# A change to a kernel

A Trainium2 kernel in raw Bass. Each change is traced through the code before it is run; then its result is given, and at the end why.

## The inputs

From the reference program:

~~~python
D_MODEL = 1024
BATCH = 1
SEQ = 256
DEPTH = 1
GRID_W = 64
CTX_LEN = 256
HGRN_HEADS = 4
HGRN_DK = 128
HGRN_DV = 128
HGRN_WIDTH = HGRN_HEADS * HGRN_DK
HGRN_CHUNK = 64
SGU_GROUPS = 4
SGU_CHUNK = 128
SGU_WIDTH = 512
SGU_GROUP_DIM = SGU_WIDTH // SGU_GROUPS
ROWS_PER_SGU_CHUNK = SGU_CHUNK // GRID_W
N_EXPERTS = 16
EXPERT_FF = 2048
CAPACITY_FACTOR = 2
N_MOD = 6
EPS = 1e-6
IN_COLS = 5 * HGRN_WIDTH + 2 * SGU_WIDTH + 2 * D_MODEL
GLA_HEADS = 4
GLA_DK = 128
GLA_DV = 256
GLA_KW = GLA_HEADS * GLA_DK
GLA_VW = GLA_HEADS * GLA_DV
GATE_RANK = 16
GATE_NORMALIZER = 16.0
GLA_CHUNK = 64
CONV_WIDTH = 1024
CONV_GROUPS = 8
CONV_K = 3
PLE_DIM = 256
SPLITS = [GLA_KW, GLA_KW, GLA_VW, GLA_VW, GATE_RANK,
          CONV_WIDTH, CONV_WIDTH, CONV_WIDTH, CONV_WIDTH,
          D_MODEL, D_MODEL]
IN_COLS_2 = sum(SPLITS)
_drawn_inputs = setup_inputs
def setup_inputs(seed=0):
    out = dict(first_inputs(seed))
    for name, value in second_inputs(seed + 1).items():
        if name != "x":
            out[name + "_2"] = value
    return out
def setup_inputs(seed=0):
    import zlib
    import numpy as np
    out = dict(_drawn_inputs(seed))
    spreads = {}
    factors = {'ctx': 7.957,
     'c_ctx': 7.812,
     'norm_ffn_w': 3.087,
     'hgrn_lb_logits': 6.969,
     'hgrn_norm_w': 5.081,
     'sgu_norm_w': 5.005,
     'sgu_b': 5.274,
     'b_merge_2': 8.0,
     'b_gk_2': 8.0,
     'gla_norm_g_2': 4.485,
     'norm_ple_g_2': 22.341}
    for name, (base, spread) in spreads.items():
        noise = np.random.default_rng([zlib.crc32(name.encode()), seed]).standard_normal(out[name].shape)
        drawn = base * np.exp(spread * noise) if base else spread * noise
        out[name] = __import__('jax').numpy.asarray(drawn.astype(out[name].dtype))
    for name, factor in factors.items():
        out[name] = (out[name] * factor).astype(out[name].dtype)
    return out
~~~

## The kernel

This version passes the check below. Parts that the changes do not touch are left out, as marked.

~~~python
from contextlib import ExitStack
import numpy as np
import concourse.bass as bass
from concourse import mybir
F32 = mybir.dt.float32
U8 = mybir.dt.uint8
FR = mybir.dt.float32r
ALU = mybir.AluOpType
ACT = mybir.ActivationFunctionType
AX = mybir.AxisListType.X
T = 256
D = 1024
NE = 16
EPS = 1e-6
SLOT = 2048
BASE, MORE, AUX = 5, 14, 6
# ... lines 17 to 30 left out
    def name(self, *event):
        self.value[event] = self.n
        return self.sem, self.step
    def at(self, *event):
        return self.sem, self.value[event] if self.counted else self.step
# ... lines 36 to 38 left out
    def matmul(self, *args, **kw):
        return self
# ... lines 41 to 43 left out
def program(nc, a, out):
    ctx = ExitStack()
    with ctx:
        names = []
        def signal(name, step=1):
            names.append(Signal(ctx.enter_context(nc.semaphore(name)), step))
            return names[-1]
# ... lines 51 to 54 left out
        def put(name, n, at=None, dtype=F32):
# ... lines 56 to 60 left out
        def both(name, n, at=None):
# ... lines 62 to 65 left out
        v2 = lambda x: x.rearrange("p (i n) -> p i n", i=2)
        flat = lambda x: x.rearrange("p h t -> p (h t)")
        pair = lambda x, hh: flat(x[:, 2 * hh:2 * hh + 2, :])
        B = [ctx.enter_context(nc.psum_tensor(f"B{i}", [128, 512], F32))[:, :] for i in range(8)]
# ... lines 70 to 133 left out
        for i, at in enumerate((XC_at, wtok_at, u_at, pt_at, HTh_at, HTh_at + SLOT)):
# ... lines 135 to 147 left out
        Gt = put("gt", 256)
        sgm = put("sgm", 512)
        YE = put("ye", 1024)
        hid, hidT = put("hid", 512), put("hidT", 512)
# ... lines 152 to 195 left out
        TILES, NO = [], {}
# ... lines 197 to 214 left out
        SECOND = len(TILES)
        for key, c0, count in (("q2", 0, 2), ("k2", 512, 2), ("v2", 1024, 4), ("cc", 4112, 4), ("xo", 5136, 4), ("cb", 3088, 4),
                               ("zc", 6160, 4), ("zo", 2048, 4), ("ga", 7184, 4), ("gc", 8208, 4)):
            (wide_tiles if key == "v2" else tiles)(key, a["w_in2"], c0, count)
# ... lines 219 to 224 left out
        def tile_slot(n):
            return (n - SECOND) % BASE if n >= SECOND else n % BASE if n else BASE - 1
        def raw(n):
            return slots[tile_slot(n)][:, 0:TILES[n][1] * TILES[n][2]]
        def lo_(n):
            return slots_r[tile_slot(n)][:, 0:TILES[n][1] * TILES[n][2]]
        def hi_(n):
            return (WH[n % 3] if n < SECOND else WH2[(n - SECOND) % 3])[:, 0:TILES[n][1] * TILES[n][2]]
# ... lines 233 to 244 left out
        EXTRA = BASE + MORE + AUX
        APART = EXTRA + 2
        LOADS = [(2 * i, 2, r) for i, r in enumerate((zone_at(2), zone_at(4), EXTRA, zone_at(0), zone_at(6), 0, 2, zone_at(8), zone_at(10), APART,
                                                      zone_at(2), zone_at(4), zone_at(0), zone_at(6)))]
        for t in range(28, 24 * NE, 4):
            r = zone_at(8) if t == 24 * NE - 4 else (0, zone_at(8), zone_at(0), zone_at(4))[(t - 28) // 4 % 4]
            LOADS += [(t, 2, r), (t + 2, 2, r + 2)] if t < 36 or t >= 24 * NE - 8 else [(t, 4, r)]
        load_of = {t: load for load in LOADS for t in range(load[0], load[0] + load[1])}
        tile_page = lambda t: load_of[t][2]
        homes = {(n, r): put(("pair" if n == 2 else "four") + str(r), n * SLOT, page(17) if r == EXTRA else slots_at + r * SLOT if r < BASE else page(r - BASE))
                 for _, n, r in LOADS if r != APART}
        apart = (slots[4], put("apart", SLOT, page(15)))
        def tile_at_page(t):
            t0, n, r = load_of[t]
            return apart[t - t0] if r == APART else homes[n, r][:, (t - t0) * SLOT:(t - t0 + 1) * SLOT]
# ... lines 260 to 266 left out
        def expert_src(t, n):
            e_, m, k = t // 24, t % 24 // 8, t % 8
            if t < 24 and m == 2:
                return a["wd"][e_, 256 * k:256 * k + 512, :].rearrange("(p c) n -> p (c n)", c=4)
            if m == 2:
                rows = a["wd"][e_, 1024 * (k // 4):1024 * (k // 4) + 1024, :].rearrange("(p c) n -> p (c n)", c=8)
            else:
                rows = a["wu" if m else "wg"][e_, 512 * (k // 4):512 * (k // 4) + 512, :].rearrange("(p c) n -> p (c n)", c=4)
            return rows[:, k % 4 * SLOT:(k % 4 + n) * SLOT]
        wpp = put("wpp", SLOT, page(16)).rearrange("p (k n) -> p k n", k=2)
# ... lines 277 to 284 left out
        units += [("v2", g, i) for g in range(2) for i in range(2)]
        units += [(n_, i) for n_ in ("cc", "xo", "cb", "zc", "zo", "ga", "gc") for i in range(4)]
        units += [(n_, c) for c in range(4) for n_ in ("a2", "c2")]
        units += [(n_, i) for n_ in ("wo2", "wpg") for i in range(4)]
        second_at = units.index(("q2", 0))
        UNIT_BANK = {key: (2, 3, 6, 7)[(u + 1) % 4] if u < second_at else (2, 3, 7, 6)[(u - second_at) % 4] for u, key in enumerate(units)}
        B_of = {key: B[b] for key, b in UNIT_BANK.items()}
        last_bank = lambda j: B_of["wpg", 3] if j == 0 else B[0]
        GELU_BEFORE = {("sv", 1, 0): ("sv", 0, 0), ("sv", 1, 1): ("sv", 0, 1),
# ... lines 294 to 301 stand in the diff
        p_ada, p_proj, p_sum, p_score, p_misc, p_exp, p_scat = (signal(n) for n in (
            "pe_ada", "pe_proj", "pe_sums", "pe_scores", "pe_misc", "pe_expert", "pe_scatter"))
        a_step, a_hi, a_left, a_sig, a_h, a_lvl, a_norm, a_moe = (signal(n) for n in (
            "act_step", "act_hi", "act_left_bank", "act_sigmoid", "act_h", "act_level", "act_norm", "act_moe"))
        v_step, v_left, v_clamp, v_h, v_lvl, v_kq, v_keep, v_mid, v_x, v_moe, v_lo = (signal(n) for n in (
            "dve_step", "dve_left_bank", "dve_clamped", "dve_h", "dve_level", "dve_operands", "dve_scores_kept",
            "dve_mid", "dve_x", "dve_moe", "dve_lo"))
        g_lvl, g_misc = (signal(n) for n in ("pool_level", "pool_misc"))
        def sync(e):
            def ada(q, k):
                s = ada_slot(q, k)
                e.dma_start(slots[s], ada_src(q, k)).then_inc(*landed[s]("ada", q, k))
            def weights(n):
                s = tile_slot(n)
                e.dma_start(kn_(raw(n), n), TILES[n][0]).then_inc(*landed[s]("w", n))
            ada(0, 0)
            ada(0, 1)
            e.dma_start(XX, a["x"].rearrange("(k p) t -> p k t", p=128)).then_inc(*l_x())
            e.dma_start(XC, a["ctx"].rearrange("(k p) t -> p k t", p=128)).then_inc(*l_c())
            weights(0)
            for k in range(2, 8):
                ada(0, k)
                if k == 3:
                    e.dma_start(ident, a["ident"]).then_inc(*l_id())
# ... lines 326 to 331 left out
            e.dma_start(wtok0[:, 0:1152], a["msk"]).then_inc(*l_msk())
# ... lines 333 to 341 left out
            e.dma_start(iot, a["iota"]).then_inc(*l_iot())
            e.dma_start(wst, a["wst"].rearrange("g s t -> s g t")).then_inc(*l_wst())
            e.dma_start(flat(bsb), a["sgu_b"].rearrange("(o g) t -> o (g t)", o=1).broadcast_to([128, 512])).then_inc(*l_bsb())
            e.dma_start(wr, a["router_w"].rearrange("(k p) n -> p k n", p=128)).then_inc(*l_wr())
            def experts(t):
                n, r = load_of[t][1:]
                if r == APART:
                    e.dma_start(apart[0], expert_src(t, 2)[:, 0:SLOT]).then_inc(*landed[APART]("expert", t))
# ... lines 350 to 356 stand in the diff
                if j < len(LATER):
                    e.wait_ge(*p_ada.at(*LATER[j - 2]))
                    ada(*LATER[j])
            for n in range(10, SECOND):
                li = n - BASE - NO["V", 0]
                if li == 1:
# ... lines 363 to 366 left out
                if li == 1:
                    e.wait_ge(*p_misc.at("wtok", 1, 1))
                    ada(*LATER[4])
                    e.wait_ge(*p_misc.at("state", 1))
# ... lines 371 to 373 left out
                if n == NO["A", 0] + BASE:
                    e.wait_ge(*p_misc.at("o", 3))
# ... lines 376 to 383 left out
            for load in LOADS[5:]:
                t = load[0]
                if t == 10:
                    e.wait_ge(*p_proj.at("b", 1, 1))
                    e.dma_start(wpp, a["wpp"].rearrange("(k p) n -> p k n", p=128)).then_inc(*l_pp())
                    for k in range(2):
                        e.dma_start(pT[k], a["pT"][128 * k:128 * k + 128, :]).then_inc(*l_pT(k))
                    e.dma_start(kn8(gkw0), a["w_in2"].rearrange("(k p) n -> p k n", p=128)[:, :, 3072:3088]).then_inc(*l_gw())
                    e.dma_start(apart[1], expert_src(18, 2)[:, SLOT:2 * SLOT]).then_inc(*landed[APART]())
                if t in (10, 12):
                    e.wait_ge(*p_proj.at("tile", SECOND - BASE + t - 9))
                elif t == 16:
                    e.wait_ge(*p_proj.at("wo", 3))
                elif before(load) is not None:
                    e.wait_ge(*p_exp.at("tile", before(load)))
                experts(t)
            for n in range(SECOND, NT):
                if n < SECOND + 4:
                    e.wait_ge(*p_exp.at("tile", last_tile(tile_slot(n))))
                elif n == SECOND + 4:
                    e.wait_ge(*p_exp.at("tile", last_tile(APART)))
# ... lines 405 to 407 left out
                if n == SECOND + BASE - 1:
                    e.wait_ge(*p_exp.at("tile", last_tile(zone_at(11))))
                    e.dma_start(wgk[0:16, :], a["w_gk2"]).then_inc(*l_gk())
            for c in range(4):
                e.wait_ge(*v_x.at("final", c))
                e.dma_start(out.rearrange("(k p) t -> p k t", p=128)[:, 2 * c:2 * c + 2, :], MG2[:, 2 * c:2 * c + 2, :]).then_inc(*stored())
            e.wait_ge(*stored.now())
        def scalar(e):
            e.dma_start(vec, a["vec"]).then_inc(*l_vec())
            e.preload_act_table_set("natural_log_exp_and_others")
            def hi(n):
                e.wait_ge(*tile_at(n))
                if SECOND <= n < SECOND + 3:
                    e.wait_ge(*p_exp.at("tile", 24 * NE - 9))
                elif n >= 3:
                    e.wait_ge(*p_proj.at("tile", n - 3))
                e.activation(hi_(n), raw(n), ACT.Copy).then_inc(*a_hi(n))
# ... lines 425 to 436 left out
            e.wait_ge(*l_vec.at())
# ... lines 438 to 440 left out
            for which, src, load, (lo, hi_b) in ((1, XX, l_x, (MK, MQ)), (0, XC, l_c, (EK, EQ))):
# ... lines 442 to 447 left out
            def rounded_h(which, k):
                r = slice(256 - 256 * which, 512 - 256 * which)
# ... lines 450 to 452 left out
            for k in range(8):
                rounded_h(0, k)
                if k in (2, 5):
                    r = slice(256, 512)
# ... lines 457 to 479 left out
            def elements(li):
# ... lines 481 to 483 left out
                if LEVELS[li] == 1:
                    kf_, kb_, K_, Q_ = split(kf, 1), split(kb, 1), split(K0, 1), split(Q0, 1)
                    e.wait_ge(*p_score.at(li - 2, 1))
                    e.activation(K_[:, :, 0, :], kf_[:, :, 0, :], ACT.Copy).then_inc(*a_step())
                    e.activation(K_[:, :, 1, :], kb_[:, :, 1, :], ACT.Copy).then_inc(*a_lvl("k", li))
# ... lines 489 to 495 left out
            def values(which):
                for i in which:
                    e.wait_ge(*p_proj.at("v", i))
                    e.activation((vc, vx)[i // 2][:, i % 2, :], B_of["v", i], ACT.Copy).then_inc(*a_left("v", i))
            def states():
                for d in range(2):
                    for i in range(2):
                        e.wait_ge(*p_misc.at("wtok", d, i))
                        e.activation(wtok[:, i, 512 * d:512 * d + 512], B[4 + i], ACT.Copy).then_inc(*a_left("wtok", d, i))
                for d in range(2):
                    e.wait_ge(*p_misc.at("state", d))
                    e.activation(St[:, d, :], B[6 + d], ACT.Copy).then_inc(*a_left("state", d))
# ... lines 508 to 570 left out
            e.activation(flat(oTh), flat(oT), ACT.Copy).then_inc(*a_h("oTh"))
            e.wait_ge(*v_mid.at("uT"))
            e.activation(flat(uTh), flat(uT), ACT.Copy).then_inc(*a_h("uTh"))
# ... lines 574 to 576 left out
            for c in range(2):
                hi(NO[("a", c), 0] + 3)
                for half in range(2):
                    k0 = 4 * c + 2 * half
                    e.wait_ge(*v_mid.at("merged", k0))
                    e.activation(MGh[:, k0:k0 + 2, :], MG[:, k0:k0 + 2, :], ACT.Copy).then_inc(*a_h("merged", k0))
                hi(NO[("b", c), 0] + 3)
            hi(NO["wo", 3])
            for k0, k1 in ((0, 1), (2, 3), (4, 5), (6, 6), (7, 7)):
                e.wait_ge(*v_x.at("mix", k1))
# ... lines 587 to 591 left out
            e.wait_ge(*v_moe.at("logits"))
            e.activation(affk, affk, ACT.Exp).then_inc(*a_step("aff"))
            for c in range(2):
                for i in range(2):
                    e.wait_ge(*p_misc.at("xt", c))
                    e.activation(H2k[:, i, 512 * c:512 * c + 512].rearrange("p (k q) -> p k q", k=4), B[2 * c + i].rearrange("p (q k) -> p k q", k=4),
                                 ACT.Copy, scale=rsc[:, i:i + 1]).then_inc(*a_left("h2k", c, i))
            def gather_first(k):
                e.wait_ge(*p_misc.at("gather first", k))
                e.activation(XS[0][:, k, 0:32], B[first_bank(k)][:, 0:32], ACT.Identity, bias=ffp[:, 8 + k:9 + k], scale=ffp[:, k:k + 1]).then_inc(*a_moe("xs first", k))
            def gather(half, k):
                b, c0 = gather_bank(half, k), 0 if half else 32
                e.wait_ge(*p_misc.at("gather", half, k))
                e.activation(XS[half][:, k, c0:256], B[b][:, 0:256 - c0], ACT.Identity, bias=ffp[:, 8 + k:9 + k], scale=ffp[:, k:k + 1]).then_inc(*a_moe("xs", half, k))
            def pp_left(c):
                e.wait_ge(*p_misc.at("pp", c))
                e.activation(pp0[:, 512 * c:512 * c + 512], B[pp_bank[c]], ACT.Copy).then_inc(*a_left("pp", c))
            for k in range(8):
                if k == 7:
                    e.wait_ge(*p_exp.at("tile", last_tile(EXTRA)))
# ... lines 612 to 615 left out
            for x in range(NE):
                e.wait_ge(*p_scat.at("g", x))
                if x:
                    e.wait_ge(*p_scat.at("scattered", x - 1))
                e.activation(Gt, B[7][:, 0:256], ACT.Copy).then_inc(*a_moe("g", x))
                sigmoid(sgm, "expert", x)
                if x < 2:
                    for k in range(8):
                        gather(x, k)
                e.wait_ge(*p_exp.at("hidT", x))
                e.activation(hidT, B[2], ACT.Copy).then_inc(*a_moe("hidT", x))
# ... lines 627 to 643 stand in the diff
            hi(SECOND + 1)
            for q in range(4):
                e.activation(sqa[:, 2 * q:2 * q + 2, :], XX[:, 2 * q:2 * q + 2, :], ACT.Square).then_inc(*a_step("sqa"))
            for k in range(8):
                e.activation(sqb[:, k, :], XX[:, k, :], ACT.Square, scale=vc_("fnw", k)).then_inc(*a_step("sqb"))
            hi(SECOND + 2)
# ... lines 650 to 654 left out
            def copy2(name, hh, dst):
                hi(NO[name, hh] + 3)
                e.wait_ge(*p_proj.at(name, hh))
                e.activation(dst, B_of[name, hh], ACT.Copy).then_inc(*a_left(name, hh))
            def values2(hh):
                if hh < 3:
                    hi(NO["v2", hh] + 2)
                g = hh // 2
                for i in range(2) if hh % 2 else ():
                    e.wait_ge(*p_proj.at("v2", g, i))
                    if (g, i) == (0, 0):
                        e.wait_ge(*v_step.at("rrc"))
                    e.activation(vk[:, i, 512 * g:512 * g + 512], B_of["v2", g, i], ACT.Identity, scale=rrc[:, i:i + 1]).then_inc(*a_left("v2", g, i))
# ... lines 668 to 684 left out
            for k in range(8):
                e.wait_ge(*v_mid.at("hn", k))
                e.activation(HNh[:, k, :], HN[:, k, :], ACT.Copy).then_inc(*a_h("hn", k))
            values2(2)
            hi(NO["v2", 3] + 2)
# ... lines 690 to 694 left out
            hi(NO["v2", 3] + 3)
# ... lines 696 to 706 left out
            def rounded(name, hh):
                into, into_h = (C2, C2h) if name == "zc" else (o2, o2h)
                e.wait_ge(*v_mid.at(name, hh))
                e.activation(pair(into_h, hh), pair(into, hh), ACT.Copy).then_inc(*a_h(name, hh))
# ... lines 711 to 722 left out
            for c in range(4):
# ... lines 724 to 726 left out
                e.activation(pair(MGh2, c), pair(MG2, c), ACT.Copy).then_inc(*a_h("merged2", c))
            for c in range(4):
                hi(NO["wo2", c] + 3)
                for k in (2 * c, 2 * c + 1):
                    e.wait_ge(*v_x.at("mix2", k))
# ... lines 732 to 740 left out
            def squares_of(c):
                e.wait_ge(*v_x.at("ple", c))
                e.activation(sqb[:, 2 * c:2 * c + 2, :], XX[:, 2 * c:2 * c + 2, :], ACT.Square).then_inc(*a_step("fin", c))
            def square_of(k):
                e.wait_ge(*v_x.at("last", k - 6))
                e.activation(sqb[:, k, :], XX[:, k, :], ACT.Square).then_inc(*a_step("fin", k))
            def weighted(*ks):
                for k in ks:
                    e.activation(MG2[:, k, :], XX[:, k, :], ACT.Copy, scale=vc_("nfin", k)).then_inc(*a_step("weighted", k))
# ... lines 750 to 764 left out
        def vector(e):
# ... lines 766 to 806 left out
            def ada_rows(q):
# ... lines 808 to 810 left out
                e.wait_ge(*p_ada.at("rows", q))
                for r in range(2):
                    e.tensor_tensor(o[:, :, :, r], i0[:, :, :, r], bias[:, :, :, r], ALU.add).then_inc(*v_mid("mod", q, r))
            e.wait_ge(*a_hi.at(0))
            e.tensor_tensor(lo_(0), raw(0), hi_(0).bitcast(F32), ALU.subtract).then_inc(*v_lo(0))
# ... lines 816 to 821 left out
            def lo(n):
                e.wait_ge(*a_hi.at(n))
                e.tensor_tensor(lo_(n), raw(n), hi_(n).bitcast(F32), ALU.subtract).then_inc(*v_lo(n))
# ... lines 825 to 1005 left out
            for h in (1, 3):
                e.wait_ge(*p_misc.at("o", h))
# ... lines 1008 to 1018 left out
            for g in range(4):
# ... lines 1020 to 1022 left out
                e.wait_ge(*p_misc.at("sgu", g // 2))
                if g == 0:
                    e.wait_ge(*l_bsb.at())
# ... lines 1026 to 1039 left out
            e.wait_ge(*l_wr.at())
# ... lines 1041 to 1046 left out
            for c in range(2):
                for which, Gt_, name in ((0, SA, "a"), (1, SB, "b")):
                    if which:
                        lo(NO[("a", c), 0] + 3)
                    if c and not which:
                        e.wait_ge(*p_misc.at("ffp"))
                        e.tensor_copy(ffp, B[4][:, 0:16]).then_inc(*v_left("ffp"))
                        e.wait_ge(*p_misc.at("lgb"))
# ... lines 1055 to 1067 left out
            for db in range(8):
                e.wait_ge(*(p_proj.at("wo", 3, "first") if db == 6 else p_proj.at("wo", db // 2)))
                if db == 2:
                    lo(NO["wo", 3])
                ps = B[7][:, 0:256] if db == 7 else B_of["wo", db // 2][:, 256 * (db % 2):256 * (db % 2) + 256]
                e.scalar_tensor_tensor(XX[:, db, :], ps, mod[:, 16 + db, 0:1],
                                       XX[:, db, :], ALU.mult, ALU.add).then_inc(*v_x("mix", db))
                if db in (1, 3, 5):
                    e.wait_ge(*a_step.at("ffn", db))
                    e.tensor_tensor(sqn[:, db - 1, :], sqn[:, db - 1, :], sqn[:, db, :], ALU.add).then_inc(*v_step("ffn pair", db))
                if db == 6:
                    e.wait_ge(*a_step.at("ffn", 6))
                if db in (3, 5, 6):
                    e.wait_ge(*v_step.now())
                    e.tensor_tensor(sqn[:, 0, :], sqn[:, 0, :], sqn[:, db // 2 * 2, :], ALU.add).then_inc(*v_step("ffn sum", db))
            bc = lambda x: x.rearrange("p (i o) -> p i o", o=1).broadcast_to([128, 2, 16])
            e.wait_ge(*p_misc.at("logits"))
# ... lines 1085 to 1091 left out
            e.tensor_tensor(affk, affk, bc(sm[:, 0:2]), ALU.subtract).then_inc(*v_moe("logits"))
# ... lines 1093 to 1097 left out
            e.tensor_tensor(affk, affk, bc(sm[:, 4:6]), ALU.mult).then_inc(*v_moe("aff"))
            w16 = wk_[0:16, :]
            e.wait_ge(*p_misc.at("aff"))
# ... lines 1101 to 1110 left out
            e.tensor_tensor(af[0:16, :], af[0:16, :], w16, ALU.mult).then_inc(*v_moe("ranks"))
            e.wait_ge(*p_misc.at("ranks"))
            e.tensor_copy(posk, B[4][:, 0:32].rearrange("p (i n) -> p i n", i=2)).then_inc(*v_left("ranks"))
            e.wait_ge(*v_left.now())
            e.wait_ge(*l_iot.at())
            io = lambda n: iot.rearrange("p (o s) -> p o s", o=1).broadcast_to([128, n, 32])
            e.wait_ge(*p_misc.at("pp", "upper rows"))
            e.tensor_tensor(Pm[:, :, 0, :], io(2), posk[:, :, 0:1].broadcast_to([128, 2, 32]), ALU.is_equal).then_inc(*v_moe("pick first"))
            for hf, es in ((0, slice(1, 8)), (1, slice(8, 16))):
                for i in range(2):
                    n = es.stop - es.start
                    e.tensor_tensor(Pm[:, i, es, :], io(n), posk[:, i, es].rearrange("p (n o) -> p n o", o=1).broadcast_to([128, n, 32]),
                                    ALU.is_equal).then_inc(*v_moe("pick", hf, i))
            def add_up(x):
                for db in range(8):
                    e.wait_ge(*p_scat.at(x, db // 2))
                    if x:
                        e.wait_ge(*v_x.at("added", x - 1, db))
                    e.scalar_tensor_tensor(XX[:, db, :], B[scat_bank(x, db // 2)][:, 256 * (db % 2):256 * (db % 2) + 256], mod[:, 40 + db, 0:1],
                                           XX[:, db, :], ALU.mult, ALU.add).then_inc(*v_x("added", x, db))
                    if x == NE - 1:
                        v_x.name("moe", db)
                        if db:
                            y_lo(db - 1)
# ... lines 1135 to 1137 left out
            for x in range(NE):
                if x:
                    add_up(x - 1)
                e.wait_ge(*p_exp.at("tile", 24 * x + 7))
                e.tensor_scalar(sgm, B[0], -43.0, None, ALU.max).then_inc(*v_clamp("expert", x))
                e.wait_ge(*a_sig.at("expert", x))
                e.tensor_tensor(sgm, sgm, B[0], ALU.mult).then_inc(*v_moe("gate", x))
                e.wait_ge(*v_moe.now())
                e.wait_ge(*p_exp.at("tile", 24 * x + 15))
                e.tensor_tensor(hid, sgm, B[1], ALU.mult).then_inc(*v_moe("hid", x))
                if x == NE - 1:
                    e.wait_ge(*a_h.at("gkw"))
                    e.tensor_tensor(gkl_, gkw0, gkh_.bitcast(F32), ALU.subtract).then_inc(*v_lo("gk"))
                if x == 1:
                    e.tensor_tensor(swf, vc_("fnw", 0, 8), vc_("nm2", 0, 8), ALU.mult).then_inc(*v_step("swf"))
                e.wait_ge(*p_exp.at("tile", 24 * x + 23))
                if x == NE - 1:
                    e.tensor_copy(YE[:, 512:768], B[4][:, 0:256]).then_inc(*v_moe("y first", x))
                    e.tensor_copy(YE[:, 768:1024], B[4][:, 256:512]).then_inc(*v_moe("y", x))
                else:
                    e.tensor_copy(YE[:, 512:1024], B[4]).then_inc(*v_moe("y", x))
            add_up(NE - 1)
            y_lo(7)
            lo(SECOND)
            lo(SECOND + 1)
            for name, sq in (("sqa", sqa), ("sqb", sqb)):
                e.wait_ge(*a_step.at(name))
# ... lines 1165 to 1168 left out
            lo(SECOND + 2)
# ... lines 1170 to 1187 left out
            e.wait_ge(*p_misc.at("rr"))
            e.tensor_copy(rrc[:, 0:2], B[5].rearrange("p (i t) -> p i t", i=4)[:, 0:2, 0]).then_inc(*v_step("rrc"))
            e.wait_ge(*p_misc.at("z"))
# ... lines 1191 to 1233 left out
            lo(NO["v2", 0] + 2)
            products2(64)
            lo(NO["v2", 1] + 2)
# ... lines 1237 to 1240 left out
            lo(NO["v2", 2] + 2)
# ... lines 1242 to 1252 left out
            lo(NO["v2", 3] + 2)
# ... lines 1254 to 1256 left out
            lo(NO["v2", 3] + 3)
            for k in range(8):
                e.scalar_tensor_tensor(XX[:, k, :], XX[:, k, :], vc_("fnw", k), rs3, ALU.mult, ALU.mult).then_inc(*v_x("two", k))
# ... lines 1260 to 1271 left out
            for hh in range(4):
# ... lines 1273 to 1285 left out
                e.wait_ge(*p_misc.at("attend", hh))
# ... lines 1287 to 1339 left out
            for c in range(4):
# ... lines 1341 to 1347 left out
                e.wait_ge(*p_misc.at("attend", 3))
# ... lines 1349 to 1352 left out
            for c in range(4):
                for db in (2 * c, 2 * c + 1):
                    e.wait_ge(*p_proj.at("wo2", c))
                    if db == 0:
                        e.wait_ge(*v_x.at("two", 7))
                    e.tensor_tensor(XX[:, db, :], B_of["wo2", c][:, 256 * (db % 2):256 * (db % 2) + 256], XX[:, db, :], ALU.add).then_inc(*v_x("mix2", db))
# ... lines 1359 to 1371 left out
            def take(c):
                x = tp2[c % 2]
                e.wait_ge(*p_proj.at("wpg", c))
                if c >= 2:
                    e.wait_ge(*v_x.at("ple", c - 2))
# ... lines 1377 to 1379 left out
            def gated(c):
# ... lines 1381 to 1384 left out
                e.tensor_tensor(pair(XX, c), pair(XX, c), x, ALU.add).then_inc(*v_x("ple", c))
# ... lines 1386 to 1459 left out
        def tensor(e):
            left = {}
            def bank(b):
                if b in left:
                    e.wait_ge(*left.pop(b))
                return B[b]
# ... lines 1466 to 1604 left out
            def wide(n, half_k, t0, ah, al, bank_last, *key):
# ... lines 1606 to 1608 left out
                e.wait_ge(*a_hi.at(n))
# ... lines 1610 to 1658 left out
            for h in range(4):
# ... lines 1660 to 1670 left out
                if h % 2:
                    mm.then_inc(*p_misc("o", h))
# ... lines 1673 to 1680 left out
            for g in range(4):
                if g % 2 == 0:
                    bank(4 + g // 2)
                if g == 0:
                    e.wait_ge(*v_mid.at("sv", 1))
                    e.wait_ge(*l_wst.at())
# ... lines 1687 to 1689 left out
                if g % 2:
                    mm.then_inc(*p_misc("sgu", g // 2))
# ... lines 1692 to 1700 left out
            mm.then_inc(*p_misc("ffp"))
            left[4] = v_left.at("ffp")
            bank(5)
            e.matmul(B[5][:, 0:16], ones, wrb_sum, start=True, stop=True).then_inc(*p_misc("lgb"))
# ... lines 1705 to 1718 left out
            def routed(k):
# ... lines 1720 to 1724 left out
                e.wait_ge(*v_x.at("mix", k))
                for i in range(2):
                    mm = e.matmul(B[5][:, 16 * i:16 * i + 16], XX[:, k, half(i)], wrs[:, k, :], start=k == 0 and i == 0, stop=k == 7 and i == 1)
                if k == 7:
                    mm.then_inc(*p_misc("logits"))
                for i in range(2):
                    mm = e.transpose(B[2 * (k // 4) + i][:, half(k % 4)], XX[:, k, half(i)], ident)
                if k % 4 == 3:
                    mm.then_inc(*p_misc("xt", k // 4))
# ... lines 1734 to 1737 left out
            for c in range(4):
# ... lines 1739 to 1756 left out
                else:
                    ps, b = next_bank("wo", 3)
                    mm3(ps[:, 0:256], n, half(0), mh, ml).then_inc(*p_proj("wo", 3, "first"))
                    routed(4)
                    routed(5)
                    wh, wl, ps = kn_(hi_(n), n), kn_(lo_(n), n), bank(7)[:, 0:256]
# ... lines 1763 to 1770 left out
                    left[7] = v_x.at("mix", 7)
                left[UNIT_BANK["wo", c]] = v_x.at("mix", 2 * c + 1 if c < 3 else 6)
# ... lines 1773 to 1790 left out
            def pp_products(c, k):
                if k == 0:
                    bank(pp_bank[c])
                for db in (2 * c, 2 * c + 1):
                    pp_product(db, k)
            def pp_product(db, k):
                b = pp_bank[db // 2]
                mm = e.matmul(B[b][:, 256 * (db % 2):256 * (db % 2) + 256], wpp[:, k, half(db)], pT[k], start=k == 0 and db % 2 == 0, stop=k == 1 and db % 2 == 1)
                if k == 0 and db == 7:
                    mm.then_inc(*p_misc("pp", "upper rows"))
                if k == 1 and db % 2:
                    mm.then_inc(*p_misc("pp", db // 2))
                    left[b] = a_left.at("pp", db // 2)
            e.wait_ge(*l_pp.at())
            e.wait_ge(*l_pT.at(1))
# ... lines 1806 to 1809 left out
            e.wait_ge(*v_moe.at("aff"))
            for i in range(2):
                mm = e.transpose(B[5][0:16, half(i)], affk[:, i, :], ident)
            mm.then_inc(*p_misc("aff"))
# ... lines 1814 to 1818 left out
            e.wait_ge(*v_moe.at("ranks"))
# ... lines 1820 to 1822 left out
            mm.then_inc(*p_misc("ranks"))
            left[4] = v_left.at("ranks")
            keep_on(2)
            def gather_first(k):
                b = first_bank(k)
                bank(b)
                if k == 0:
                    e.wait_ge(*v_moe.at("pick first"))
# ... lines 1831 to 1833 left out
                mm.then_inc(*p_misc("gather first", k))
                left[b] = a_moe.at("xs first", k)
            def gather(hf, k):
                b, c0 = gather_bank(hf, k), 0 if hf else 32
                bank(b)
                if k == 0:
                    e.wait_ge(*v_moe.at("pick", hf, 1))
                for i in range(2):
                    mm = e.matmul(B[b][:, 0:256 - c0], H2k[:, i, half(k)], Pm[:, i, 8 * hf + c0 // 32:8 * hf + 8, :], start=i == 0, stop=i == 1)
# ... lines 1843 to 1863 stand in the diff
                return w[:, 512 * j:512 * j + 512] if t < 24 else w.rearrange("p (u q h c) -> p u h q c", u=2, h=2, c=4)[:, j // 2, j % 2]
            def up(x, m, b):
                bank(b)
                for k in range(8):
                    t = 24 * x + 8 * m + k
                    if x == 0 and m == 0:
# ... lines 1870 to 1873 left out
                    if t == load_of[t][0]:
                        e.wait_ge(*landed[tile_page(t)].at("expert", t))
                    if m == 0 and x in (0, 1, 8):
                        e.wait_ge(*(a_moe.at("xs", x // 8, k) if x else a_moe.at("xs first", k)))
                    for j in range(4):
                        mm = e.matmul(B[b][32 * j:32 * j + 32, :], XS[x // 8][:, k, 32 * (x % 8):32 * (x % 8) + 32], columns(t, j), start=k == 0, stop=k == 7)
                    mm.then_inc(*p_exp("tile", t))
                    if m == 0 and x and k == 3:
                        scatter(x - 1)
            for x in range(NE):
                up(x, 0, 0)
                left[0] = v_moe.at("gate", x)
# ... lines 1886 to 1889 left out
                mm.then_inc(*p_scat("g", x))
                left[7] = a_moe.at("g", x)
                up(x, 1, 1)
                left[1] = v_moe.at("hid", x)
                e.wait_ge(*v_moe.at("hid", x))
                bank(2)
                for c in range(4):
                    mm = e.transpose(B[2][:, half(c)], hid[:, c::4], ident)
                mm.then_inc(*p_exp("hidT", x))
                left[2] = a_moe.at("hidT", x)
# ... lines 1900 to 1923 stand in the diff
            yh, yl = (lambda k: YH[:, k, :]), (lambda k: YL[:, k, :])
            def three(ps, wh, wl, xh, xl, k, first, final):
                e.matmul(ps, wh, xh(k), start=first, stop=False)
                e.matmul(ps, wh, xl(k), start=False, stop=False)
                return e.matmul(ps, wl, xh(k), start=False, stop=final)
            def both_halves(name, c, xh, xl, ready, runs, extra=None):
# ... lines 1930 to 1932 left out
                wh, wl = kn_(hi_(n), n), kn_(lo_(n), n)
# ... lines 1934 to 1948 left out
                for k in ks:
                    mm = three(B[1][0:16, 0:256], wgh[:, k, :], wgl[:, k, :], yh, yl, k, k == 0, k == 7)
                if 7 in ks:
                    mm.then_inc(*p_proj("gk"))
                    left[1] = v_left.at("gk")
# ... lines 1954 to 1961 stand in the diff
                for j in range(2):
                    e.matmul(ps[:, 256 * j:256 * j + 256], wh[:, k, half(j)], yh(k), start=k == 0 and j == 0, stop=False)
                    e.matmul(ps[:, 256 * j:256 * j + 256], wh[:, k, half(j)], yl(k), start=False, stop=False)
                low_gate((k,))
            e.wait_ge(*v_lo.at(n))
# ... lines 1967 to 1983 left out
            mm.then_inc(*p_misc("rr"))
# ... lines 1985 to 1987 left out
            e.wait_ge(*l_gk.at())
            for h in range(4):
                mm = e.matmul(B[h // 2][:, 256 * (h % 2):256 * (h % 2) + 256], wgk[0:16, half(h)], gkl[0:16, :], start=True, stop=True)
            mm.then_inc(*p_misc("z"))
            left[0], left[1] = v_left.at("z", 0, 1), v_left.at("z", 1, 1)
            two("k2", 1, NO["k2", 1], yh, yl, v_left)
            def values2(hh):
                for i in range(2):
                    wide(NO["v2", hh], hh % 2, 128 * i, YH, YL, i == 1, "v2", hh // 2, i)
# ... lines 1997 to 2026 left out
            for hh in range(4):
# ... lines 2028 to 2030 left out
                if hh == 0:
                    e.wait_ge(*v_keep.at("leaf", 1))
                    e.wait_ge(*a_left.at("v2", 1, 1))
                for w in range(2):
                    ps = B[b][:, 256 * w:256 * w + 256]
                    vs = slice(256 * hh + 128 * w, 256 * hh + 128 * w + 128)
                    e.matmul(ps, vk[:, 0, vs], PTv[:, 0, hh, :], start=True, stop=False)
                    mm = e.matmul(ps[:, 128:256], vk[:, 1, vs], PTv[:, 1, hh, 128:256], start=False, stop=True)
                mm.then_inc(*p_misc("attend", hh))
# ... lines 2040 to 2118 left out
def pack(inp):
# ... lines 2120 to 2122 left out
    parts = [c2.reshape(16, 128).T, col(inp["ada_b"]), col(inp["norm_mix_w"]), col(inp["norm_ffn_w"]),
# ... lines 2124 to 2155 left out
~~~

## The check

Each version is built for the chip and then run in the instruction-level simulator with its race detector on. The run must end, and the outputs must be finite and agree with the reference within bounds. A version can fail by a data race, a semaphore race, a deadlock, NaN or inf, wrong values, a read of memory that it has not written, or a refusal by the build. The simulator fills memory that was never written with NaN and refuses most reads of bytes that still belong to an earlier tile. The race detector takes semaphore waits and drains, with what follows from them, as order. Queue order serves between TensorE's matmuls and transposes, except in the row-tile case below; on another engine it does not order a compute instruction's write after an earlier compute instruction's read, whatever the distance. It also counts as data races, when nothing orders them, two engines on one PSUM bank and 32-partition quadrant, reads included; two matmuls from different row tiles of one tiling mode into one bank and quadrant; and two Pool instructions in which different Q7 cores both read or both write the same 16 partitions, the cores being counted from each operand's start partition. A wait on an engine's compute instruction covers its earlier compute instructions. Most reads of SBUF or PSUM bytes last written under another tensor's name are refused, padding included.

## Change 1, to the kernel above

~~~diff
--- before.py
+++ after.py
@@ -294,8 +294,8 @@
                        ("u", 0): ("sv", 1, 0), ("u", 1): ("sv", 1, 1)}
         gather_bank = lambda hf, k: 6 + k % 2 if hf else (4, 6)[k % 2]
         scat_bank = lambda x, q: (5, 6, 0, 4)[q] if x == NE - 1 else 5 + q % 2
-        l_vec, l_x, l_c, l_id, l_msk, l_iot, l_wst, l_bsb, l_wr, l_gw, l_gk, l_pp, l_pT, l_last = (
-            signal(n, 16) for n in ("l_vec", "l_x", "l_ctx", "l_id", "l_msk", "l_iota", "l_wst", "l_bsb", "l_wr", "l_gkw", "l_wgk", "l_wpp", "l_pT", "l_last_down"))
+        l_vec, l_x, l_c, l_id, l_msk, l_iot, l_wst, l_bsb, l_wr, l_gw, l_gk, l_pp, l_pT, l_last, l_left_columns = (
+            signal(n, 16) for n in ("l_vec", "l_x", "l_ctx", "l_id", "l_msk", "l_iota", "l_wst", "l_bsb", "l_wr", "l_gkw", "l_wgk", "l_wpp", "l_pT", "l_last_down", "l_left_columns"))
         landed = [signal(f"landed{i}", 16) for i in range(BASE + MORE + AUX + 3)]
         stored = signal("stored", 16)
         tile_at = lambda n: landed[tile_slot(n)].at("w", n)
@@ -350,7 +350,9 @@
                     return
                 if t == 24 * NE - 2:
                     e.dma_start(homes[n, r][:, 0:SLOT], expert_src(t, 2)[:, 0:SLOT]).then_inc(*l_last())
-                    e.dma_start(homes[n, r][:, SLOT:2 * SLOT], expert_src(t, 2)[:, SLOT:2 * SLOT]).then_inc(*landed[r]("expert", t + 1))
+                    into, rows = v2(homes[n, r][:, SLOT:2 * SLOT]), v2(expert_src(t, 2)[:, SLOT:2 * SLOT])
+                    e.dma_start(into[:, :, 0:512], rows[:, :, 0:512]).then_inc(*l_left_columns())
+                    e.dma_start(into[:, :, 512:1024], rows[:, :, 512:1024]).then_inc(*landed[r]("expert", t + 1))
                     return
                 e.dma_start(homes[n, r], expert_src(t, n)).then_inc(*landed[r]("expert", t))
             def later(j):
@@ -627,17 +629,21 @@
                 if x == NE - 1:
                     e.wait_ge(*l_gw.at())
                     e.activation(gkh_, gkw0, ACT.Copy).then_inc(*a_h("gkw"))
-                e.wait_ge(*p_exp.at("tile", 24 * x + 23))
                 if x == NE - 1:
+                    e.wait_ge(*p_misc.at("left columns"))
                     e.activation(YE[:, 0:256], B[3][:, 0:256], ACT.Copy).then_inc(*a_moe("y first", x))
                     e.activation(YE[:, 256:512], B[3][:, 256:512], ACT.Copy).then_inc(*a_moe("y", x))
-                else:
+                e.wait_ge(*p_exp.at("tile", 24 * x + 23))
+                if x < NE - 1:
                     e.activation(YE[:, 0:512], B[3], ACT.Copy).then_inc(*a_moe("y", x))
-            e.wait_ge(*tile_at(SECOND))
             e.wait_ge(*p_exp.at("tile", 24 * NE - 9))
-            e.activation(hi_(SECOND)[:, 0:1024], raw(SECOND)[:, 0:1024], ACT.Copy).then_inc(*a_hi("first half"))
             for k in range(8):
                 if k == 2:
+                    e.wait_ge(*tile_at(SECOND))
+                    for quarter in range(2):
+                        part = slice(512 * quarter, 512 * quarter + 512)
+                        e.activation(hi_(SECOND)[:, part], raw(SECOND)[:, part], ACT.Copy).then_inc(*a_hi("quarter", quarter))
+                if k == 4:
                     e.activation(hi_(SECOND)[:, 1024:2048], raw(SECOND)[:, 1024:2048], ACT.Copy).then_inc(*a_hi(SECOND))
                 e.wait_ge(*v_x.at("moe", k))
                 e.activation(YH[:, k, :], XX[:, k, :], ACT.Identity, scale=swf[:, k:k + 1]).then_inc(*a_h("y", k))
@@ -1843,21 +1849,19 @@
                 mm.then_inc(*p_misc("gather", hf, k))
                 left[b] = a_moe.at("xs", hf, k)
             gather_first(0)
+            def scatter_quarter(x, q):
+                b = scat_bank(x, q)
+                bank(b)
+                for j in range(2):
+                    mm = e.matmul(B[b][:, 256 * j:256 * j + 256], YE[:, half(2 * q + j)], Gt, start=True, stop=True)
+                mm.then_inc(*p_scat(x, q))
+                left[b] = v_x.at("added", x, 2 * q + 1)
             def scatter(x):
                 e.wait_ge(*a_moe.at("g", x))
-                if x < NE - 1:
-                    e.wait_ge(*a_moe.at("y", x))
-                    e.wait_ge(*v_moe.at("y", x))
+                e.wait_ge(*a_moe.at("y", x))
+                e.wait_ge(*v_moe.at("y", x))
                 for q in range(4):
-                    if x == NE - 1:
-                        e.wait_ge(*(a_moe, v_moe)[q // 2].at("y" if q % 2 else "y first", x))
-                    b = scat_bank(x, q)
-                    bank(b)
-                    for j in range(2):
-                        db = 2 * q + j
-                        mm = e.matmul(B[b][:, 256 * j:256 * j + 256], YE[:, half(db)], Gt, start=True, stop=True)
-                    mm.then_inc(*p_scat(x, q))
-                    left[b] = v_x.at("added", x, 2 * q + 1)
+                    scatter_quarter(x, q)
                 p_scat.name("scattered", x)
             def columns(t, j):
                 w = tile_at_page(t)
@@ -1900,24 +1904,40 @@
                 e.wait_ge(*a_moe.at("hidT", x))
                 bank(3)
                 bank(4)
-                for j in range(4):
+                def down(t, part):
+                    j = (t % 24 - 16) // 2
+                    for db, c, r in part:
+                        mm = e.matmul(B[3 + db][32 * r:32 * r + 32, :], hidT[:, 128 * c + 32 * j:128 * c + 32 * j + 32],
+                                      v2(tile_at_page(t + c // 2))[:, c % 2, 512 * db:512 * db + 512], start=j == 0, stop=j == 3)
+                    return mm
+                for j in range(4 if x < NE - 1 else 3):
                     t = 24 * x + 16 + 2 * j
-                    parts = [[(db, c, c) for db in range(2) for c in range(4)]]
-                    if x == NE - 1 and j == 3:
-                        parts = [[(0, 0, 0), (0, 1, 1), (1, 0, 2), (1, 1, 3)], [(0, 2, 2), (0, 3, 3), (1, 2, 0), (1, 3, 1)]]
-                    for i, part in enumerate(parts):
-                        if t + i == load_of[t][0] or len(parts) == 2:
-                            e.wait_ge(*(l_last.at() if i < len(parts) - 1 else landed[tile_page(t)].at("expert", t + i)))
-                        for db, c, r in part:
-                            mm = e.matmul(B[3 + db][32 * r:32 * r + 32, :], hidT[:, 128 * c + 32 * j:128 * c + 32 * j + 32],
-                                          v2(tile_at_page(t + c // 2))[:, c % 2, 512 * db:512 * db + 512], start=j == 0, stop=j == 3)
-                    mm.then_inc(*p_exp("tile", t + 1))
+                    if t == load_of[t][0]:
+                        e.wait_ge(*landed[tile_page(t)].at("expert", t))
+                    down(t, [(db, c, c) for db in range(2) for c in range(4)]).then_inc(*p_exp("tile", t + 1))
                     p_exp.name("tile", t)
                     if x == NE - 1 and j:
                         keep_on(4, 1)
                 left[3] = a_moe.at("y", x)
                 left[4] = v_moe.at("y", x)
-            scatter(NE - 1)
+            x, t = NE - 1, 24 * NE - 2
+            e.wait_ge(*l_last.at())
+            down(t, [(0, 0, 0), (0, 1, 1), (1, 0, 2), (1, 1, 3)])
+            e.wait_ge(*l_left_columns.at())
+            down(t, [(0, 2, 2), (0, 3, 3)]).then_inc(*p_misc("left columns"))
+            e.wait_ge(*a_moe.at("g", x))
+            e.wait_ge(*a_moe.at("y first", x))
+            scatter_quarter(x, 0)
+            e.wait_ge(*landed[tile_page(t + 1)].at("expert", t + 1))
+            down(t, [(1, 2, 0), (1, 3, 1)]).then_inc(*p_exp("tile", t + 1))
+            p_exp.name("tile", t)
+            e.wait_ge(*a_moe.at("y", x))
+            scatter_quarter(x, 1)
+            e.wait_ge(*v_moe.at("y first", x))
+            scatter_quarter(x, 2)
+            e.wait_ge(*v_moe.at("y", x))
+            scatter_quarter(x, 3)
+            p_scat.name("scattered", x)
             p_exp.name("last")
             second(e, left, bank, next_bank, two, mm3, wide, half, keep_on)
         def second(e, left, bank, next_bank, two, mm3, wide, half, keep_on):
@@ -1954,8 +1974,9 @@
             n = NO["q2", 0]
             ps, b = next_bank("q2", 0)
             wh, wl = kn_(hi_(n), n), kn_(lo_(n), n)
-            e.wait_ge(*a_hi.at("first half"))
             for k in range(8):
+                if k in (0, 2):
+                    e.wait_ge(*a_hi.at("quarter", k // 2))
                 if k == 4:
                     e.wait_ge(*a_hi.at(n))
                 e.wait_ge(*v_h.at("y", k))
~~~

### Trace

1. Hunks in order.
 - Signals: one DMA semaphore `l_left_columns` is added.
 - `experts(382)`: the second-slot DMA becomes two, columns 0:512 of each row on `l_left_columns` and columns 512:1024 on `landed[r]`.
 - ScalarE: for x=15 both B[3] copies wait on `p_misc` "left columns", and the wait for tile 383 comes after them. The rounding of `hi_(SECOND)` becomes two 512-wide quarters at k=2 and the rest at k=4.
 - TensorE scatter: factored into `scatter_quarter`.
 - TensorE down: factored into `down`; the last step of x=15 is unrolled with quarters between its pieces.
 - `second`: waits on "quarter" 0 and 1 at k=0 and 2.

2. DMA shapes. For t=382: 382%24=22, m=2, k=6, and k%4=2. `rows[:, 2*SLOT:4*SLOT]` is 4096 wide, so `[:, SLOT:2*SLOT]` is 2048 wide. `v2` gives [128, 2, 1024] on both sides. The slices [:, :, 0:512] and [:, :, 512:1024] together cover every element once. Both keep partitions in dim 0 and a contiguous last dim, which is the legal form. Both DMAs follow the same `before(load)` wait as the old one, so the page is free.

3. Does each DMA wait cover its bytes? `down` reads `v2(tile_at_page(t + c // 2))[:, c % 2, 512*db:...]`.
 - Piece 1 is (0,0),(0,1),(1,0),(1,1) in (db,c). c//2=0 is slot 382, covered by `l_last`.
 - Piece 2 is (0,2),(0,3). Slot 383, columns 0:512, is covered by `l_left_columns`.
 - Piece 3 is (1,2),(1,3). Columns 512:1024 are covered by `landed[...]("expert", 383)`.
 The load is (382, 2, r), so `tile_page(383)` is the same r that `experts` increments. The Trainium skill's DMA page warns that two in-flight DMAs that share a semaphore can fill each other's count. The three sit on three different ones, and each of the two named events belongs to one DMA.

4. Accumulation. `j = (t % 24 - 16) // 2` is 3 for t=382, so start is False and stop is True. For x=15 the loop runs j=0,1,2, with t=376,378,380. The loads (376,2), (378,2) and (380,2) each begin at t, so each is waited for. For x<15 the loop still runs j=0..3 with the same parts as before. In the last step db=0 uses r=0,1,2,3 and db=1 uses r=2,3,0,1, the same pairing as before. All use the full 128 rows of `hidT`, hence one row tile.

5. Is B[3] complete and quiet when ScalarE reads it? "left columns" is on the final db=0 matmul. The other db=0 strips are in piece 1 or earlier in piece 2, and the wait covers earlier TensorE instructions. After it TensorE writes bank 5 (`scat_bank(15,0)=5`), then db=1 of piece 3 in B[4], then bank 6. No write to B[3] runs beside either ScalarE copy. For j=3 `keep_on(4, 1)` is only removed, adding no access. The collision question closes.

6. B[4]. VectorE still waits for `p_exp` tile 383, now raised by piece 3, the last db=1 matmul. `scatter_quarter(15,3)` writes B[4] after `v_moe` "y", which follows both VectorE copies out of it.

7. Other banks of the scatter. `scatter(14)` left bank 5 with added(14,5) and bank 6 with added(14,7). Both additions run in `add_up(14)`, which VectorE issues before the gate of x=15, so neither blocks for ever. Bank 0 is guarded by `left[0] = v_moe gate`. `left[3]` and `left[4]` are set before the final pieces, but only q=3 calls `bank(4)`, after its own wait, and nothing pops bank 3 in between.

8. YE. Could ScalarE overwrite YE[:, 0:256] while scatter 14 still reads it? `scatter(14)` is issued in `up(15, 0)` at k=3, ahead of "left columns" on TensorE, so that wait orders it. Readers:
 - q0 reads 0:256 after ScalarE "y first".
 - q1 reads 256:512 after `a_moe` "y".
 - q2 reads 512:768 after VectorE "y first".
 - q3 reads 768:1024 after `v_moe` "y".
 VectorE writes 512: onward while q0 and q1 read other bytes. `Gt` is covered by `a_moe.at("g", x)` before q0.

9. Deadlock around the new handshake. TensorE waits for the left columns, whose DMA needs only earlier tiles. ScalarE wakes on "left columns" and gives "y first". TensorE does q0, then waits for the right columns, also issued independently. It raises tile 383, which frees ScalarE's moved wait and VectorE. No edge goes back, and earlier ScalarE work (`gkw`, `hidT`) does not wait for piece 3.

10. ScalarE's rounding. The removed early wait is `tile_at(SECOND)`; it returns at k=2 before the first read of `raw(SECOND)`. Did it also protect YH, written at k=0? The last load on page 0 is t=364 (336/4=84, 84%4=0), ending at tile 367. The kept wait for tile 375 is later on TensorE, and `v_x` "moe" follows `p_scat(15,0)`, later still. That wait for 375 also precedes the writes of `hi_(SECOND)`.

11. Quarter against k. The tile is 2048 wide over eight k, and `wh[:, k, half(j)]` takes 256 columns per k. k=0,1 use 0:512, k=2,3 use 512:1024, and k=4..7 use 1024:2048. TensorE waits "quarter" 0 at k=0, 1 at k=2 and `a_hi.at(n)` at k=4. ScalarE names them in that order. VectorE `lo(SECOND)` overwrites the raw slot only after `a_hi.at(SECOND)`, the third activation, which covers both quarters. The old name "first half" has no remaining printed reader.

12. Could this section stall? ScalarE at k=2 waits for the weight DMA, which depends on tile 367 and preceding sync work. VectorE's `add_up(15)` calls `y_lo(db-1)`, presumably waiting for a ScalarE y (its body is left out). Even y 1 then needs only that DMA and "moe" 1. ScalarE's y k needs "moe" k, raised before `y_lo(k)`. TensorE finishes the whole scatter before the `second` loop, so its wait for quarter 0 holds nothing up.

13. Counts and names. `p_exp("tile", 383)` followed by `name("tile", 382)` keeps the old values, and "scattered" is named after q3. The rebinding of `x, t` in `tensor` is read by no printed closure, since `down`, `up` and `scatter` take arguments. One more semaphore stays below the 256 on the core, of which some are reserved.

14. Weighing. No printed line leaves an access unordered. The riskiest new one is ScalarE reading B[3] while `down` is unfinished. It closes because the "left columns" increment is on the last db=0 matmul and piece 3 touches only B[4]. The left-out parts (`y_lo`, `keep_on`) carry a small remaining doubt. The forecast is that the version passes.

Verdict before the run: it passes the check (chance of passing: 90 in 100).

### Result

The version passed the check. It also gave the right result on a Trainium2 chip.

## Why change 1 passed

A near version failed with a data race:

~~~text
PsumBankConflict: PSUM bank conflict (core 0): Activation READ(B3) and the earlier DVE READ(B3) both use PSUM bank 3, partitions 0-31, and nothing orders them: the earlier instruction is DVE instruction #523 and engine Activation is only synchronized with DVE instructions through #521.
Prior Instruction I-3101 : DVE TensorCopy wait:S[pe_misc]>=47 out=[dt.float32@ye_148_set+256:[[1024, 128], [1, 256]]] in=[dt.float32@B3_set+256:[[512, 128], [1, 256]]]  update:S[dve_moe]++1
[cut]
~~~

From that version to this one:

~~~diff
--- before.py
+++ after.py
@@ -632,9 +632,8 @@
                 if x == NE - 1:
                     e.wait_ge(*p_misc.at("left columns"))
-                    e.activation(YE[:, 0:256], B[3][:, 0:256], ACT.Copy).then_inc(*a_moe("y left", x))
+                    e.activation(YE[:, 0:256], B[3][:, 0:256], ACT.Copy).then_inc(*a_moe("y first", x))
+                    e.activation(YE[:, 256:512], B[3][:, 256:512], ACT.Copy).then_inc(*a_moe("y", x))
                 e.wait_ge(*p_exp.at("tile", 24 * x + 23))
-                if x == NE - 1:
-                    e.activation(YE[:, 512:768], B[4][:, 0:256], ACT.Copy).then_inc(*a_moe("y", x))
-                else:
+                if x < NE - 1:
                     e.activation(YE[:, 0:512], B[3], ACT.Copy).then_inc(*a_moe("y", x))
             e.wait_ge(*p_exp.at("tile", 24 * NE - 9))
@@ -1158,9 +1157,7 @@
                 if x == 1:
                     e.tensor_tensor(swf, vc_("fnw", 0, 8), vc_("nm2", 0, 8), ALU.mult).then_inc(*v_step("swf"))
-                if x == NE - 1:
-                    e.wait_ge(*p_misc.at("left columns"))
-                    e.tensor_copy(YE[:, 256:512], B[3][:, 256:512]).then_inc(*v_moe("y left", x))
                 e.wait_ge(*p_exp.at("tile", 24 * x + 23))
                 if x == NE - 1:
+                    e.tensor_copy(YE[:, 512:768], B[4][:, 0:256]).then_inc(*v_moe("y first", x))
                     e.tensor_copy(YE[:, 768:1024], B[4][:, 256:512]).then_inc(*v_moe("y", x))
                 else:
@@ -1930,12 +1927,12 @@
             down(t, [(0, 2, 2), (0, 3, 3)]).then_inc(*p_misc("left columns"))
             e.wait_ge(*a_moe.at("g", x))
-            e.wait_ge(*a_moe.at("y left", x))
+            e.wait_ge(*a_moe.at("y first", x))
             scatter_quarter(x, 0)
             e.wait_ge(*landed[tile_page(t + 1)].at("expert", t + 1))
             down(t, [(1, 2, 0), (1, 3, 1)]).then_inc(*p_exp("tile", t + 1))
             p_exp.name("tile", t)
-            e.wait_ge(*v_moe.at("y left", x))
+            e.wait_ge(*a_moe.at("y", x))
             scatter_quarter(x, 1)
-            e.wait_ge(*a_moe.at("y", x))
+            e.wait_ge(*v_moe.at("y first", x))
             scatter_quarter(x, 2)
             e.wait_ge(*v_moe.at("y", x))
~~~

The easiest place to break was the early evacuation of B[3], while TensorE still had the right columns to add. "left columns" is raised by the last db=0 matmul, and the later piece `[(1, 2, 0), (1, 3, 1)]` writes only B[4]. Both B[3] halves are then copied by ScalarE and both B[4] halves by VectorE, so each bank has one reader. TensorE comes back to B[4] in quarter 3, only after `v_moe.at("y", x)`.

The near version gave `YE[:, 0:256]` from B[3] to ScalarE and `B[3][:, 256:512]` to VectorE, both released by "left columns". The message names that pair: Activation READ(B3) against the DVE TensorCopy at +256, DVE instruction #523, with Activation synchronized only through #521. Disjoint columns do not help. The rule is in the check and the message, and the Trainium skill's PSUM page agrees: two engines on one bank and quadrant collide, reads included, disjoint columns too. The near version also split B[4] between the two engines after tile 383; that pair was likely unordered too, but the message as printed does not report it. The change of `v_moe` and `a_moe` waits on TensorE follows from the new ownership.

The trace in hindsight. The forecast was right. Step 5 decided it, with step 6 for B[4], though neither says outright that ScalarE alone reads B[3] and VectorE alone reads B[4]. Step 12 is false in "Even y 1 then needs only that DMA and "moe" 1": the wait `tile_at(SECOND)` stands under `if k == 2`, so y 0 and y 1 are issued before it, and y 2 is the first that needs the DMA. Its conclusion of no stall stands. The other counts hold on recount: t=376, 378, 380; page 0 last loaded at 364 to 367; banks 5, 6, 0, 4. Step 12 on `y_lo` rested on left-out lines, and step 14 kept `y_lo` and `keep_on` open. The pass settles both for the simulator, and the correct chip run found no wrong result.

To carry over. When a PSUM evacuation is split between ScalarE and VectorE to start earlier, check that the two never touch the same bank and quadrant unordered; disjoint columns and read-only access do not make it safe.
